# A change to a kernel

A Trainium2 kernel in raw Bass. Each change is traced through the code before it is run; then its result is given, and at the end why.

## The inputs

From the reference program:

~~~python
D_MODEL = 1024
BATCH = 1
SEQ = 512
DEPTH = 1
RET_HEADS = 4
RET_DK = 128
RET_DV = 256
RET_CHUNK = 128
ROPE_BASE = 10000.0
ATT_PATTERNS = ((128, 1), (512, 4), (2048, 16))
ATT_GROUPS = 3
ATT_HEADS_PER_GROUP = 4
ATT_HEADS = ATT_GROUPS * ATT_HEADS_PER_GROUP
ATT_DH = 128
ATT_QBLOCK = 128
REL_BUCKETS = 32
REL_MAX_EXACT = REL_BUCKETS // 2
REL_MAX_DIST = 2048
N_EXPERTS = 32
TOP_K = 4
D_EXPERT = D_MODEL
SWIGLU_LIMIT = 7.0
SWIGLU_ALPHA = 1.702
MOE_BLOCK = 128
EPS = 1e-6
GN_EPS = 1e-5
RET_QK_W = RET_HEADS * RET_DK
RET_V_W = RET_HEADS * RET_DV
ATT_W = ATT_HEADS * ATT_DH
ATT_OUT_W = ATT_HEADS_PER_GROUP * ATT_DH
IN_SPLITS = (RET_QK_W, RET_QK_W, RET_V_W, RET_V_W, ATT_W, ATT_W, ATT_W, D_MODEL, D_MODEL)
IN_W = 9728
MIX_WIDTH = D_MODEL
DA_HEADS = 4
DA_QK_DIM = 64
DA_V_DIM = 2 * DA_QK_DIM
DA_WIDTH = DA_HEADS * DA_V_DIM
GLA_HEADS = 4
GLA_V_DIM = 64
GLA_K_DIM = GLA_V_DIM // 2
GLA_WIDTH = GLA_HEADS * GLA_V_DIM
GLA_GATE_RANK = 16
GLA_GATE_NORM = 16.0
def setup_inputs(seed=0):
    out = dict(first_inputs(seed))
    for name, value in second_inputs(seed + 1).items():
        if name != "x":
            out[name + "_2"] = value
    for name, value in third_inputs(seed + 2).items():
        if name != "x":
            out[name + "_3"] = value
    return out
def setup_inputs(seed=0):
    import zlib
    import numpy as np
    out = dict(_drawn_inputs(seed))
    spreads = {}
    factors = {'b_mlp1': 5.074,
     'b_mlp2': 5.02,
     'rwkv_k_k_3': 6.966,
     'rwkv_ln_w_3': 8.0,
     'rwkv_ln_b_3': 8.0,
     'norm_final_3': 2.692}
    for name, (base, spread) in spreads.items():
        noise = np.random.default_rng([zlib.crc32(name.encode()), seed]).standard_normal(out[name].shape)
        drawn = base * np.exp(spread * noise) if base else spread * noise
        out[name] = jnp.asarray(drawn.astype(out[name].dtype))
    for name, factor in factors.items():
        out[name] = (out[name] * factor).astype(out[name].dtype)
    return out
~~~

## The kernel

This version passes the check below. Parts that the changes do not touch are left out, as marked.

~~~python
import math
from contextlib import ExitStack
import numpy as np
import concourse.bass as bass
from concourse import mybir
F32 = mybir.dt.float32
F32R = mybir.dt.float32r
I32 = mybir.dt.int32
ALU = mybir.AluOpType
ACT = mybir.ActivationFunctionType
AX = mybir.AxisListType.X
P = 128
D = 1024
# ... lines 14 to 17 left out
SLOT = 2048
# ... lines 19 to 28 left out
SPLIT = ("ret", "gate_a", "ret_o", "att", "gate_b", "w_o", "b2_qkv", "b2_rest", "b2_out", "b2_up", "b2_down",
# ... lines 30 to 33 left out
    def add(self, stage, chunk):
        n = len(self.chunks)
        first, _ = self.span.get(stage, (n, n))
        self.span[stage] = (first, n + 1)
        self.chunks.append(chunk)
        self.slot_loads[n % RING] += len(chunk)
        self.landed_at.append(16 * self.slot_loads[n % RING])
# ... lines 41 to 47 left out
def whole(w):
    return [(512, 0, 512, w.rearrange("p (k n) -> p k n", n=512))]
def rows(w, k0, nk, c0, n=512):
    return [(n, 0, n, w[k0 * P:(k0 + nk) * P, c0:c0 + n].rearrange("(k p) n -> p k n", p=P))]
class Kit:
    def __init__(self, nc, ctx, A, out, stream):
        self.nc, self.ctx, self.A, self.out, self.stream, self.scoped = nc, ctx, A, out, stream, []
        self.ring = self.sb(ctx, "ring", [P, RING, SLOT])
# ... lines 56 to 102 left out
    def dve_link(self, ins):
        self.dve_order_n += 1
        ins.then_inc(self.dve_order, 1)
        self.nc.vector.wait_ge(self.dve_order, self.dve_order_n)
# ... lines 107 to 128 left out
def linear(K, stage, kind, src, per_unit, act=None, dve=None, act_runs_ahead=2):
# ... lines 130 to 193 left out
HALF = SLOT // 2
class SplitAhead:
    def __init__(self, K, n):
        self.K, self.nc = K, K.nc
# ... lines 198 to 230 left out
class SplitWeights(SplitAhead):
# ... lines 232 to 251 left out
    def rows(self, out, x, w, r0, nr, opens, closes):
        for k in range(nr):
            for a, b in ((0, 0), (1, 0), (0, 1)):
                ins = self.nc.tensor.matmul(out, x(a, r0 + k), w[:, b, k, :],
                                            start=(opens and r0 + k + a + b == 0),
                                            stop=(closes and r0 + k == KD - 1 and b == 1))
        return ins
# ... lines 259 to 283 left out
def linear_split(K, stage, kind, src, per_unit, act=None, dve=None, act_runs_ahead=2, paired=True):
# ... lines 285 to 400 left out
            @block.sync
            def _(sp):
                for key, v in vectors:
                    n = v.shape[0] // P
                    K.load(sp, raw[at[key]:at[key] + n, :], v.rearrange("(k p) -> k p", p=P))
            @block.tensor
            def _(pe):
                pe.wait_ge(K.loads, K.loads_n)
                nc.tensor.transpose(K.ps[:, 0, 0:r], raw[0:r, :], K.ident[0:r, 0:r]).then_inc(turned, 1)
            @block.vector
            def _(ve):
                ve.wait_ge(turned, 1)
                nc.vector.tensor_copy(cols[:, :], K.ps[:, 0, 0:r]).then_inc(copied, 1)
    return cols, at
def modulation(K, stage, c_cols, bias, gates, scale1, shift1, scale2, shift2, g1, g2):
    nc = K.nc
    first, last = K.stream.span[stage]
    sig_done, cs_done, evac = K.sem(f"{stage}_sig"), K.sem(f"{stage}_cs"), K.sem(f"{stage}_evac")
    copied, summed = K.sem(f"{stage}_copied"), K.sem(f"{stage}_summed")
    ahead = SplitAhead(K, last)
    with ExitStack() as ctx:
        sg = K.sb(ctx, f"{stage}_sg", [P, KD])
        cs = K.sb(ctx, f"{stage}_c", [P, KD, 32])
        parts = K.sb(ctx, f"{stage}_parts", [P, 2, 512])
        heads = K.sb(ctx, f"{stage}_heads", [P, P])
        cv = K.sb(ctx, f"{stage}_cv", [P, KD])
        brow = K.sb(ctx, f"{stage}_b", [P, 512])
        sel = K.sb(ctx, f"{stage}_sel", [P, 12, P])
        diag = K.sb(ctx, f"{stage}_diag", [P, 4, P])
        cols = K.sb(ctx, f"{stage}_cols", [P, 6, KD])
        with nc.Block() as block:
            @block.sync
            def _(sp):
                K.load(sp, brow[0:12, :], bias.rearrange("(s n) -> s n", n=512))
                if K.x_source is not None:
                    for n in range(RING):
                        K.issue(sp, n)
                    sp.dma_start(K.x[:, :, :], K.x_source).then_inc(K.x_loaded, 16)
                K.refill(sp, first, last)
                if K.x_source is not None:
                    sp.wait_ge(K.x_loaded, 16)
                    K.x_source = None
            @block.scalar
            def _(sc):
                nc.scalar.activation(sg[:, :], c_cols, ACT.Sigmoid).then_inc(sig_done, 1)
                for s in range(12):
                    sc.wait_ge(K.chunk_used, first + 2 * s + 2)
                    if s >= 2:
                        sc.wait_ge(summed, s - 1)
                    nc.scalar.activation(parts[:, s % 2, :], K.ps[:, s % 2, :], ACT.Copy).then_inc(copied, 1)
                ahead.high_ahead(sc)
            @block.gpsimd
            def _(po):
                ahead.low_ahead(po)
            @block.tensor
            def _(pe):
                pe.wait_ge(cs_done, 1)
                pe.wait_ge(K.loads, K.loads_n)
                def total(s):
                    if s >= 4:
                        pe.wait_ge(evac, s - 3)
                    out = K.ps[:, 4 + s % 4, :]
                    nc.tensor.matmul(out, sel[0:12, s, :], brow[0:12, :], start=True, stop=False)
                    pe.wait_ge(copied, s + 1)
                    nc.tensor.matmul(out, heads[:, :], parts[:, s % 2, :], start=False, stop=True).then_inc(summed, 1)
                for s in range(12):
                    if s >= 2:
                        pe.wait_ge(copied, s - 1)
                    for c in range(2):
                        n = first + 2 * s + c
                        K.wait_chunk(pe, n)
                        for k in range(4):
                            ins = nc.tensor.matmul(K.ps[32 * k:32 * k + 32, s % 2, :], cs[:, 4 * c + k, :],
                                                   K.slot(n)[:, k, :], start=(c == 0), stop=(c == 1))
                        ins.then_inc(K.chunk_used, 1)
                    if s:
                        total(s - 1)
                total(11)
            @block.vector
            def _(ve):
# ... lines 481 to 487 stand in the diff
                for s in range(12):
                    ve.wait_ge(summed, s + 1)
                    out, sec, half = K.ps[:, 4 + s % 4, :], s // 2, s % 2
                    if sec in (2, 5):
                        nc.vector.tensor_copy(gates[:, sec // 3, half * 512:(half + 1) * 512], out).then_inc(evac, 1)
                        continue
                    K.dve_link(nc.vector.tensor_tensor(diag[:, :, :], out.rearrange("p (k q) -> p k q", q=P),
                                                       K.ident[:, :].unsqueeze(1).to_broadcast([P, 4, P]), ALU.mult))
                    K.dve_link(nc.vector.tensor_reduce(cols[:, sec, half * 4:half * 4 + 4], diag[:, :, :], AX,
                                                       ALU.add))
                    nc.vector.tensor_copy(sg[:, 0:1], cols[:, sec, 0:1]).then_inc(evac, 1)
                for scale, shift, g, sec in ((scale1, shift1, g1, 0), (scale2, shift2, g2, 3)):
                    K.dve_link(nc.vector.tensor_copy(shift, cols[:, sec, :]))
                    K.dve_link(nc.vector.scalar_tensor_tensor(scale, cols[:, sec + 1, :], 1.0, g, ALU.add, ALU.mult))
def normalise(K, name, xn, scale, shift, dst):
    nc = K.nc
    squared, var, root, normed, turned = (K.sem(f"{name}_{s}") for s in ("squared", "var", "root", "normed", "turned"))
    with ExitStack() as ctx:
        ss = K.sb(ctx, f"{name}_ss", [P, NT])
        sd = K.sb(ctx, f"{name}_sd", [P, NT])
        with nc.Block() as block:
            @block.scalar
            def _(sc):
                for t in range(NT):
                    ins = nc.scalar.activation(xn[:, t, :], K.x[:, t, :], ACT.Square, accum_out=ss[:, t:t + 1])
                ins.then_inc(squared, 1)
                sc.wait_ge(var, 1)
                nc.scalar.activation(sd[:, :], ss[:, :], ACT.Sqrt).then_inc(root, 1)
                for k in range(0, KD, 2):
                    sc.wait_ge(turned, k + 1)
                    bias = shift[:, k:k + 1] if shift is not None else 0.0
                    nc.scalar.activation(dst[:, k, :], K.ps[:, k, :], ACT.Identity, scale=scale[:, k:k + 1], bias=bias)
            @block.vector
            def _(ve):
                ve.wait_ge(squared, 1)
                nc.vector.tensor_scalar(ss[:, :], ss[:, :], 1.0 / D, EPS, ALU.mult, ALU.add).then_inc(var, 1)
                ve.wait_ge(root, 1)
                K.dve_link(nc.vector.reciprocal(ss[:, :], sd[:, :]))
                for t in range(NT):
                    nc.vector.tensor_scalar(xn[:, t, :], K.x[:, t, :], ss[:, t:t + 1], None, ALU.mult)\
                        .then_inc(normed, 1)
                for k in range(1, KD, 2):
                    ve.wait_ge(turned, k + 1)
                    if shift is not None:
                        nc.vector.tensor_scalar(dst[:, k, :], K.ps[:, k, :], scale[:, k:k + 1], shift[:, k:k + 1],
                                                ALU.mult, ALU.add)
                    else:
                        nc.vector.tensor_scalar(dst[:, k, :], K.ps[:, k, :], scale[:, k:k + 1], None, ALU.mult)
            @block.tensor
            def _(pe):
                pe.wait_ge(normed, NT)
                for k in range(KD):
                    for t in range(NT):
                        ins = nc.tensor.transpose(K.ps[:, k, t * P:(t + 1) * P], xn[:, t, k * P:(k + 1) * P],
                                                  K.ident[:, :])
                    ins.then_inc(turned, 1)
def final_norm(K, name, gain, write_out):
    nc = K.nc
    squared, var, root, done = (K.sem(f"{name}_{s}") for s in ("squared", "var", "root", "done"))
    with ExitStack() as ctx:
        ss = K.sb(ctx, f"{name}_ss", [P, NT])
        sd = K.sb(ctx, f"{name}_sd", [P, NT])
        gb = K.sb(ctx, f"{name}_g", [P, D])
        junk = K.sb(ctx, f"{name}_junk", [P, D])
        with nc.Block() as block:
            @block.sync
            def _(sp):
                K.load(sp, gb[:, :], gain.rearrange("(a n) -> a n", a=1).partition_broadcast(P))
                if write_out:
                    for t in range(NT):
                        sp.wait_ge(done, t + 1)
                        K.store(sp, K.out[0, t * P:(t + 1) * P, :], K.x[:, t, :])
                    sp.wait_ge(K.stores, K.stores_n)
            @block.scalar
            def _(sc):
                for t in range(NT):
                    if t:
                        sc.wait_ge(squared, t)
                    nc.scalar.activation(junk[:, :], K.x[:, t, :], ACT.Square, accum_out=ss[:, t:t + 1])\
                        .then_inc(squared, 1)
                sc.wait_ge(var, 1)
                nc.scalar.activation(sd[:, :], ss[:, :], ACT.Sqrt).then_inc(root, 1)
            @block.vector
            def _(ve):
                ve.wait_ge(squared, NT)
                nc.vector.tensor_scalar(ss[:, :], ss[:, :], 1.0 / D, EPS, ALU.mult, ALU.add).then_inc(var, 1)
                ve.wait_ge(root, 1)
                ve.wait_ge(K.loads, K.loads_n)
                K.dve_link(nc.vector.reciprocal(ss[:, :], sd[:, :]))
                for t in range(NT):
                    nc.vector.scalar_tensor_tensor(K.x[:, t, :], K.x[:, t, :], ss[:, t:t + 1], gb[:, :],
                                                   ALU.mult, ALU.mult).then_inc(done, 1)
def add_residual(K, stage, src, per_unit, gate=None):
    nc = K.nc
    def dve(j, banks):
        x = K.x[:, :, j * 512:(j + 1) * 512]
        if gate is not None:
            g = gate[:, j * 512:(j + 1) * 512].unsqueeze(1).to_broadcast([P, NT, 512])
            K.dve_link(nc.vector.tensor_tensor(banks, banks, g, ALU.mult))
        return nc.vector.tensor_tensor(x, banks, x, ALU.add)
    linear_split(K, stage, "N", src, per_unit, dve=dve, paired=False)
RH, RDK, RDV = 4, 128, 256
AH, AG = 4, 3
RQ, RK_, RV, RG = 0, RH * RDK, 2 * RH * RDK, 2 * RH * RDK + RH * RDV
AQ = RG + RH * RDV
AK_ = AQ + AG * AH * P
AV = AK_ + AG * AH * P
GA = AV + AG * AH * P
GB = GA + D
# ... lines 597 to 606 stand in the diff
        st.add("ret", columns(w_in, (RG + h * RDV, RDV)))
    for i in range(4):
        st.add("gate_a", columns(w_in, (GA + 256 * i, 256)))
    for i in range(4):
        st.add("ret_o", columns(A["w_ret_o"][0], (256 * i, 256)))
    for h in range(AH):
        for g in range(AG):
            st.add("att", columns(w_in, (AQ + (g * AH + h) * P, P), (AK_ + (g * AH + h) * P, P)))
        st.add("att", columns(w_in, (AV + (AH + h) * P, P), (AV + (2 * AH + h) * P, P)))
        st.add("att", columns(w_in, (AV + h * P, P)))
    for i in range(4):
        st.add("gate_b", columns(w_in, (GB + 256 * i, 256)))
    for i in range(2):
        st.add("att_o", rows(A["w_att_o"][0], 0, 4, 512 * i))
    for j in range(2):
        for c in range(2):
            st.add("w_o", rows(A["w_o"][0], 4 * c, 4, 512 * j))
    for i in range(RING):
        st.add("moe", whole(A["w_experts"][0, i]))
def retention(K, pair, retT):
    nc, A = K.nc, K.A
    first, _ = K.stream.span["ret"]
    raw_done, rot_done, turn_done = K.sem("ret_raw"), K.sem("ret_rot"), K.sem("ret_turned")
    sc_done, mask_done, y_done = K.sem("ret_scores"), K.sem("ret_masked"), K.sem("ret_y")
    var_done, sd_done, ret_done = K.sem("ret_var"), K.sem("ret_sd"), K.sem("ret_normed")
    tr_done, out_done, g_done = K.sem("ret_transposed"), K.sem("ret_copied"), K.sem("ret_gated")
    with ExitStack() as ctx:
        cos = K.sb(ctx, "rope_cos", [P, S])
        sin = K.sb(ctx, "rope_sin", [P, S])
        rot = K.sb(ctx, "rope_rot", [P, P])
        decay = K.sb(ctx, "decay", [P, RH, NT, P])
        raw, qk, t1 = K.hT[:, 0:2, :], K.hT[:, 2:4, :], K.hT[:, 4:6, :]
        y = K.hT[:, 6:8, :].rearrange("p a (t n) -> p (a t) n", n=RDV)
        W = SplitWeights(K, "ret")
        v = K.sb(ctx, "ret_v", [P, NT, RDV])
        sg = K.sb(ctx, "ret_sg", [P, NT, RDV])
        pt = K.sb(ctx, "ret_pt", [P, NT, S])
        stats = K.sb(ctx, "ret_stats", [P, NT, 6])
        mv = K.sb(ctx, "ret_mv", [P, NT, 2])
        sd = K.sb(ctx, "ret_sdv", [P, NT])
        ps = K.ps
        with nc.Block() as block:
            @block.sync
            def _(sp):
                for dst, key in ((cos, "k_cos"), (sin, "k_sin"), (rot, "k_rot")):
                    K.load(sp, dst[:, :], A[key])
                K.load(sp, decay[:, :, :, :], A["k_decay"])
                K.refill(sp, first, first + 3 * RH)
            @block.tensor
            def _(pe):
                pe.wait_ge(K.loads, K.loads_n)
                for h in range(RH):
                    n = first + 3 * h
                    if h:
                        pe.wait_ge(out_done, h)
                    W.tiles(pe, n, pair, ps[:, 0:2, :])
                    if h:
                        pe.wait_ge(ret_done, h)
                    for c in (1, 2):
                        for r0, nr, place in W.halves[n + c]:
                            w = W.ready(pe, n + c, place)
                            for t in range(NT):
                                out = ps[:, 2 + 2 * c + t // 2, (t % 2) * 256:(t % 2) * 256 + 256]
                                ins = W.rows(out, lambda a, k: pair[:, a, k, t * P:(t + 1) * P], w, r0, nr, t % 2 == 0, t % 2 == 1)
                            W.used(ins, place)
                    pe.wait_ge(raw_done, 2 * h + 1)
                    for i in range(2):
                        ins = nc.tensor.matmul(ps[:, 2 + i, :], rot[:, :], raw[:, i, :], start=True, stop=True)
                    ins.then_inc(turn_done, 1)
                    pe.wait_ge(rot_done, h + 1)
                    for j in range(NT):
                        ins = nc.tensor.matmul(ps[:, j, j * P:], qk[:, 1, j * P:(j + 1) * P], qk[:, 0, j * P:],
                                               start=True, stop=True)
                        ins.then_inc(sc_done, 1)
                    pe.wait_ge(raw_done, 2 * h + 2)
                    pe.wait_ge(mask_done, NT * (h + 1))
                    for i in range(NT):
                        for j in range(i + 1):
                            ins = nc.tensor.matmul(ps[:, 4 + i // 2, (i % 2) * 256:(i % 2) * 256 + 256],
                                                   pt[:, j, i * P:(i + 1) * P], v[:, j, :],
# ... lines 687 to 772 left out
def bias_tables(K, name, rel, hot_dram, jobs, heads):
# ... lines 774 to 777 left out
    with ExitStack() as ctx:
        rb = K.sb(ctx, f"{name}_rel", [33, heads])
        rbb = K.sb(ctx, f"{name}_relb", [33, heads, P])
        hot = K.sb(ctx, f"{name}_hot", [33, hot_dram.shape[1]])
        row = K.sb(ctx, f"{name}_rowb", [P, 2, 1024])
        with nc.Block() as block:
# ... lines 784 to 799 left out
            def _(ve):
# ... lines 801 to 803 left out
                nc.vector.tensor_copy(rbb[:, :, :], rb[:, :].unsqueeze(2).to_broadcast([33, heads, P]))\
# ... lines 805 to 823 left out
def dilated(K, pair, attT, T0, T12):
# ... lines 825 to 831 left out
    with ExitStack() as ctx:
# ... lines 833 to 840 left out
        with nc.Block() as block:
# ... lines 842 to 845 left out
            def _(pe):
# ... lines 847 to 860 left out
                for h in range(AH):
# ... lines 862 to 866 left out
                    for r0, nr, place in W.halves[n + 3]:
                        w = W.ready(pe, n + 3, place)
                        for t in range(NT):
                            out = ps[:, 6 + t // 2, (t % 2) * 256:(t % 2) * 256 + 256]
                            ins = W.rows(out, lambda a, k: pair[:, a, k, t::4], w, r0, nr, t % 2 == 0, t % 2 == 1)
                        W.used(ins, place)
                    pe.wait_ge(proj, 5 * h + 1)
                    for r0, nr, place in W.halves[n + 4]:
                        w = W.ready(pe, n + 4, place)
                        for t in range(NT):
                            ins = W.rows(ps[:, 0, t * P:(t + 1) * P], lambda a, k: pair[:, a, k, t * P:(t + 1) * P],
# ... lines 878 to 977 left out
    A = K.A
# ... lines 979 to 1108 left out
ROWS = S + P
class Experts:
    def __init__(self, K, bufs):
        self.K, self.nc, self.B = K, K.nc, bufs
# ... lines 1113 to 1254 left out
    def pool_keep(self, po, u):
# ... lines 1256 to 1258 left out
        self.nc.gpsimd.tensor_copy(self.B["rows"][:, :], self.B["source"][:, :]).then_inc(self.kept, 1)
    def pool_aim(self, po, u):
# ... lines 1261 to 1263 left out
        self.nc.gpsimd.tensor_copy(self.B["target"][:, :], self.B["rows"][:, :]).then_inc(self.aimed, 1)
# ... lines 1265 to 1370 left out
def mixture(K, posm, gate, gsplit, units, rows, gates_f):
    nc, A, ring = K.nc, K.A, K.stream
    first, last = ring.span["moe"]
    unit_e, unit_f, unit_at, unit_last = units
    h_rows, y_rows = rows
    assert last - first == RING and 12 % RING == 0 and PER % HALVES == 0 and PER % 6 == 0
    loads0, after = K.loads_n, SplitAhead(K, last)
    with ExitStack() as ctx:
# ... lines 1379 to 1383 left out
        B = {"ps_posm": table[:, 0:NT * EXPERTS].rearrange("p (t e) -> p t e", e=EXPERTS),
# ... lines 1385 to 1392 left out
             "rows": sb("rows", [P, 1], I32), "target": sb("target", [P, 1], I32), "xg": sb("xg", [P, D]), "xe": sb("xe", [P, 2, KD, CAP], F32R),
# ... lines 1394 to 1523 left out
def block1(K):
    nc, A = K.nc, K.A
    with ExitStack() as ctx:
        gates = K.sb(ctx, "b1_gates", [P, 2, D])
        mods = K.sb(ctx, "b1_mods", [P, 4, KD])
        cols, at = load_columns(K, "b1_cols", [("c", A["c"][0]), ("g_mix", A["g_mix"][0]), ("g_ffn", A["g_ffn"][0])], ctx)
        col = lambda key, n: cols[:, at[key]:at[key] + n]
        modulation(K, "mod1", col("c", KD), A["b_ada"][0], gates, mods[:, 0, :], mods[:, 1, :], mods[:, 2, :],
                   mods[:, 3, :], col("g_mix", KD), col("g_ffn", KD))
        with nc.sbuf_tensor("b1_xn", [P, NT, D], F32) as xn:
            normalise(K, "b1_norm", xn, mods[:, 0, :], mods[:, 1, :], K.hT)
        with nc.sbuf_tensor("b1_merged", [P, KD, S], F32) as merged:
            with nc.sbuf_tensor("b1_pair", [P, 2, KD, S], F32R) as pair:
# ... lines 1537 to 1545 left out
                with nc.sbuf_tensor("b1_attT", [P, AH, S], F32) as attT:
                    with ExitStack() as tables:
# ... lines 1548 to 1552 left out
                        bias_tables(K, "b1_bias", A["rel_bias"], A["k_hot1"], jobs, AG * AH)
# ... lines 1554 to 1562 left out
            add_residual(K, "w_o", merged, 2, gate=gates[:, 0, :])
        with ExitStack() as mctx:
# ... lines 1565 to 1570 left out
            rows = [nc.dram_tensor(f"moe_{s}_rows", (ROWS, D), F32, kind="Internal").ap() for s in ("h", "y")]
            with nc.sbuf_tensor("b1_xn2", [P, NT, D], F32) as xn:
                normalise(K, "b1_norm2", xn, mods[:, 2, :], mods[:, 3, :], K.hT)
                route(K, A["w_router"][0], A["b_router"][0], posm, gate, gsplit, units, xn, rows[0])
            mixture(K, posm, gate, gsplit, units, rows, gates[:, 1, :])
# ... lines 1576 to 1612 left out
def plan_ffn(st, name, w_gate, gate0, w_up, up0, w_down):
# ... lines 1614 to 1616 left out
    for j in range(2):
        for k in range(0, FFN_T, 4):
            st.add(f"{name}_down", rows(w_down, k, min(4, FFN_T - k), 512 * j))
def plan_block2(st, A):
    w = A["w_in_2"][0]
    for c0 in (C2_Q, C2_K, C2_V):
        for c in range(2):
            st.add("b2_qkv", rows(w, 4 * c, 4, c0))
# ... lines 1625 to 1627 left out
    for j in range(2):
        for c in range(2):
            st.add("b2_out", rows(A["w_out_2"][0], 4 * c, 4, 512 * j))
    plan_ffn(st, "b2", A["w_gate_2"][0], 0, A["w_up_2"][0], 0, A["w_down_2"][0])
def group_norm(K, name, view, groups, width, eps, centre=False):
# ... lines 1633 to 1656 left out
def turn_tiles(K, name, sources, dests, scale=None):
# ... lines 1658 to 1761 left out
    nc, ps, A = K.nc, K.ps, K.A
# ... lines 1763 to 1782 left out
        st = K.sb(ctx, "gla_st", [P, 8, GH * GDV])
# ... lines 1784 to 1912 left out
    nc, ps, A = K.nc, K.ps, K.A
# ... lines 1914 to 1960 left out
    nc, A = K.nc, K.A
# ... lines 1962 to 1997 left out
                    ve.wait_ge(K.chunk_used, first + 1)
                    nc.vector.tensor_copy(glrT[:, :], K.ps[0:16, 0, :])
            with ExitStack() as da:
                group_norm(K, "b2_qkn", qk[:, :, :, :].rearrange("p a t (h d) -> p (a t h) d", d=DQK), 64, DQK, EPS)
                gq = K.sb(da, "b2_gq", [P, 2])
                lv = K.sb(da, "b2_lv", [P, 4, DQK])
                lp = K.sb(da, "b2_lp", [P, 2, DQK])
                ls = K.sb(da, "b2_ls", [P, 2])
                neg_lam = K.sb(da, "b2_neg_lam", [P, 1])
                lsum, lexp = K.sem("b2_lam_sum"), K.sem("b2_lam_exp")
                with nc.Block() as block:
                    @block.sync
                    def _(sp):
                        for i, key in enumerate(("q_norm_g_2", "k_norm_g_2")):
                            for m in range(2):
                                K.load(sp, gq[m * DQK:(m + 1) * DQK, i:i + 1],
                                       A[key][0].rearrange("(p a) -> p a", a=1))
                        K.load(sp, lv[:, :, :].rearrange("p a n -> p (a n)"),
                               A["lambda_vecs_2"].rearrange("o a n -> o (a n)").partition_broadcast(P))
                    @block.vector
                    def _(ve):
                        ve.wait_ge(K.loads, K.loads_n)
                        K.dve_link(nc.vector.scalar_tensor_tensor(gq[:, 0:1], gq[:, 0:1], float(DQK) ** -0.5,
                                                                  gq[:, 1:2], ALU.mult, ALU.mult))
                        K.dve_link(nc.vector.tensor_tensor(lp[:, :, :], lv[:, 0:4:2, :], lv[:, 1:4:2, :], ALU.mult))
                        nc.vector.tensor_reduce(ls[:, :], lp[:, :, :], AX, ALU.add).then_inc(lsum, 1)
                        ve.wait_ge(lexp, 1)
                        K.dve_link(nc.vector.tensor_tensor(neg_lam[:, :], ls[:, 1:2], ls[:, 0:1], ALU.subtract))
                        K.dve_link(nc.vector.tensor_scalar(neg_lam[:, :], neg_lam[:, :], LAM_INIT, None, ALU.subtract))
                    @block.scalar
                    def _(sc):
                        sc.wait_ge(lsum, 1)
                        nc.scalar.activation(ls[:, :], ls[:, :], ACT.Exp).then_inc(lexp, 1)
                TB = K.sb(da, "b2_TB", [P, DH, S])
                bias_tables(K, "b2_bias", A["rel_bias_2"], A["k_hot2"],
                            [(h, 0, 640, 1, 127, TB[:, h, :]) for h in range(DH)], DH)
                qkT = K.sb(da, "b2_qkT", [P, 2, DH, S])
                turn_tiles(K, "b2_qkT",
                           [(lambda t, i=i: qk[:, i // DH, t, (i % DH) * P:(i % DH + 1) * P]) for i in range(2 * DH)],
                           [qkT[:, i // DH, i % DH, :] for i in range(2 * DH)],
                           scale=lambda i: gq[:, 0:1] if i < DH else None)
                diff_attention(K, "da", qkT[:, 0, :, :], qkT[:, 1, :, :], v, TB, neg_lam[:, :], qk[:, 0, :, :])
            a_out = qk[:, 0, :, :]
            group_norm(K, "b2_subln", a_out.rearrange("p t (h d) -> p (t h) d", d=DV), NT * DH, DV, EPS)
            with nc.sbuf_tensor("b2_sg", [P, DV], F32) as sg:
                with nc.Block() as block:
                    @block.sync
                    def _(sp):
                        K.load(sp, sg[:, :], A["da_subln_g_2"][0].rearrange("(a n) -> a n", a=1).partition_broadcast(P))
                    @block.vector
                    def _(ve):
                        ve.wait_ge(K.loads, K.loads_n)
                        K.dve_link(nc.vector.tensor_scalar(sg[:, :], sg[:, :], 1.0 - LAM_INIT, None, ALU.mult))
                        o = a_out.rearrange("p t (h d) -> p (t h) d", d=DV)
                        K.dve_link(nc.vector.tensor_tensor(o, o, sg[:, :].unsqueeze(1).to_broadcast([P, NT * DH, DV]),
                                                           ALU.mult))
            with nc.sbuf_tensor("b2_bout", [P, NT, 256], F32) as b_out:
                gla(K, glrT, rest[:, 0, :, :], rest[:, 1, :, :], rest[:, 2, :, :], b_out)
                turn_tiles(K, "b2_mixT",
                           [(lambda t, i=i: a_out[:, t, i * P:(i + 1) * P]) for i in range(4)] +
                           [(lambda t, i=i: b_out[:, t, i * P:(i + 1) * P]) for i in range(2)],
                           [mixedT[:, i, :] for i in range(6)])
            pooling(K, rest[:, 3, :, :], cols[:, at["pool"]:at["pool"] + 2], mixedT)
            add_residual(K, "b2_out", mixedT, 2)
        with nc.sbuf_tensor("b2_xn2", [P, NT, D], F32) as xn:
            normalise(K, "b2_norm2", xn, cols[:, at["g2"]:at["g2"] + KD], None, K.hT)
        with nc.sbuf_tensor("b2_ffT", [P, FFN_T, S], F32) as ffT:
            with nc.sbuf_tensor("b2_hpair", [P, 2, KD, S], F32R) as pair:
                split_rows(K, "b2_hpair", K.hT, pair)
                swiglu_up(K, "b2_up", pair, ffT)
            add_residual(K, "b2_down", ffT, 6)
HD = 64
C3_FQ, C3_FK, C3_FV, C3_FF = 0, 256, 512, 768
C3_RW = 772
C3_MQ, C3_MK, C3_MV = 2564, 2820, 3076
RW_T = 4
RW_H = 8
CT = P // RWKV_C
DECAY_SCALE = -math.exp(-0.5)
GN_EPS_3 = 64e-5
# ... lines 2078 to 2086 stand in the diff
        st.add("b3_v", columns(w, (c0, 256)))
    st.add("b3_f", columns(w, (C3_FF, 4)))
    for i in range(7):
        st.add("b3_rw", columns(w, (C3_RW + 256 * i, 256)))
    for j in range(2):
        for c in range(2):
            st.add("b3_out", rows(A["w_out_3"][0], 4 * c, 4, 512 * j))
    plan_ffn(st, "b3", A["w_up_3"][0], 0, A["w_up_3"][0], FFN, A["w_down_3"][0])
def forget_sums(K, fcols, neg_f):
    nc, ps, A = K.nc, K.ps, K.A
    absd, expd, lnd, spread, summed = (K.sem(f"ff_{n}") for n in "abs exp ln spread sum".split())
    with ExitStack() as ctx:
        fb = K.sb(ctx, "ff_b", [P, 4])
        tri = K.sb(ctx, "ff_tri", [P, P])
        az = K.sb(ctx, "ff_az", [P, NT, 4])
        lfb = K.sb(ctx, "ff_lfb", [P, NT, 4, P])
        with nc.Block() as block:
            @block.sync
            def _(sp):
                K.load(sp, fb[:, :], A["fox_f_bias_3"][0].rearrange("(a n) -> a n", a=1).partition_broadcast(P))
                K.load(sp, tri[:, :], A["k_upto"])
            @block.vector
            def _(ve):
                ve.wait_ge(K.loads, K.loads_n)
                K.dve_link(nc.vector.tensor_tensor(fcols[:, :, :], fcols[:, :, :],
                                                   fb[:, :].unsqueeze(1).to_broadcast([P, NT, 4]), ALU.add))
                nc.vector.scalar_tensor_tensor(az[:, :, :], fcols[:, :, :], -1.0, fcols[:, :, :], ALU.mult, ALU.max)\
                    .then_inc(absd, 1)
                K.dve_link(nc.vector.tensor_scalar(fcols[:, :, :], fcols[:, :, :], 0.0, None, ALU.min))
                ve.wait_ge(lnd, 1)
                K.dve_link(nc.vector.tensor_tensor(fcols[:, :, :], az[:, :, :], fcols[:, :, :], ALU.subtract))
                nc.vector.tensor_copy(lfb[:, :, :, :].rearrange("p t h n -> p (t h) n"),
                                      fcols[:, :, :].rearrange("p t h -> p (t h)").unsqueeze(2)
                                      .to_broadcast([P, NT * 4, P])).then_inc(spread, 1)
                ve.wait_ge(summed, 1)
                nc.vector.tensor_copy(neg_f, ps[:, 0:4, :])
            @block.scalar
            def _(sc):
                sc.wait_ge(absd, 1)
                nc.scalar.activation(az[:, :, :], az[:, :, :], ACT.Exp, scale=-1.0).then_inc(expd, 1)
                sc.wait_ge(expd, 1)
                nc.scalar.activation(az[:, :, :], az[:, :, :], ACT.Ln, bias=1.0).then_inc(lnd, 1)
            @block.tensor
            def _(pe):
                pe.wait_ge(spread, 1)
                for h in range(4):
                    for s in range(NT):
                        for t in range(s + 1):
                            ins = nc.tensor.matmul(ps[:, h, s * P:(s + 1) * P], lfb[:, t, h, :],
                                                   tri[:, :] if t == s else K.ones[:, :], start=(t == 0), stop=(t == s))
                ins.then_inc(summed, 1)
def causal_attention(K, qkT, v, neg_f, y):
    nc, ps, A = K.nc, K.ps, K.A
    scores, biased, diag, maxed, softmax, turned, pT_ready, av, stored = (
        K.sem(f"ca_{n}") for n in "scores biased diag maxed softmax turned pT av stored".split())
    U = 4 * NT
    with ExitStack() as ctx:
        s = K.sb(ctx, "ca_s", [P, 2, 2, S])
        pT = K.sb(ctx, "ca_pTs", [P, 2, S])
        nm = K.sb(ctx, "ca_nm", [P, 2, 2])
        l = K.sb(ctx, "ca_l", [P, 2, 2])
        mask = K.sb(ctx, "ca_mask", [P, P])
        with nc.Block() as block:
            @block.sync
            def _(sp):
                K.load(sp, mask[:, :], A["k_future"])
            @block.tensor
            def _(pe):
                def score(u):
                    g, i = u // NT, u % NT
                    q, k = 4 * (g // 2) + g % 2, 4 * (g // 2) + 2 + g % 2
                    if u >= 2:
                        pe.wait_ge(biased, u - 1)
                    for m in range(2):
                        r = slice(m * HD, (m + 1) * HD)
                        ins = nc.tensor.matmul(ps[:, 2 * (u % 2) + m, 0:(i + 1) * P], qkT[r, q, i * P:(i + 1) * P],
                                               qkT[r, k, 0:(i + 1) * P], start=True, stop=True)
                    ins.then_inc(scores, 1)
                score(0)
                for u in range(U):
# ... lines 2167 to 2254 left out
    nc, ps, A = K.nc, K.ps, K.A
# ... lines 2256 to 2364 left out
    nc, ps, A = K.nc, K.ps, K.A
# ... lines 2366 to 2388 left out
        st = K.sb(ctx, "rs_st", [P, CT + 1, RW_T, HD])
# ... lines 2390 to 2598 left out
def rwkv_finish(K, y, sgT, vtok, bonus):
    nc, ps, A = K.nc, K.ps, K.A
    group_norm(K, "rw_gn", y[:, :, :].rearrange("p t (h d) -> p (t h) d", d=HD), NT * RW_H, HD, GN_EPS_3, centre=True)
    gated = K.sem("rf_gate")
    with ExitStack() as ctx:
        g2 = K.sb(ctx, "rf_g2", [P, 512])
        lw = K.sb(ctx, "rf_lw", [P, 2, 512])
        with nc.Block() as block:
# ... lines 2607 to 2618 left out
            def _(ve):
# ... lines 2620 to 2623 left out
                heads = lambda a: a[:, :, :].rearrange("p t (h d) -> p (t h) d", d=HD)
                K.dve_link(nc.vector.tensor_tensor(heads(vtok), heads(vtok),
# ... lines 2626 to 2701 left out
def block3(K):
    nc, A = K.nc, K.A
    with ExitStack() as ctx:
        gates = K.sb(ctx, "b3_gates", [P, 2, D])
        mods = K.sb(ctx, "b3_mods", [P, 4, KD])
        names = [("c", "c_3"), ("g1", "norm_mix_3"), ("g2", "norm_ffn_3"), ("mu", "rwkv_mu_3"), ("w0", "rwkv_w0_3"),
# ... lines 2708 to 2711 left out
        modulation(K, "mod3", col("c", KD), A["b_mod_3"][0], gates, mods[:, 0, :], mods[:, 1, :], mods[:, 2, :],
# ... lines 2713 to 2755 left out
        with ExitStack() as ffn:
            ffT = K.sb(ffn, "b3_ffT", [P, FFN_T, S])
            cw01, _ = load_columns(K, "b3_cw01", [("0", A["conv_w_3"][0, 0]), ("1", A["conv_w_3"][0, 1])], ffn)
            cw2b, _ = load_columns(K, "b3_cw2b", [("2", A["conv_w_3"][0, 2]), ("b", A["conv_b_3"][0])], ffn)
            n = 2 * FFN_T
            with nc.sbuf_tensor("b3_hpair", [P, 2, KD, S], F32R) as pair:
                split_rows(K, "b3_hpair", K.hT, pair)
                conv_up(K, "b3_up", pair, lambda j: (cw01, cw2b)[j // 2][:, (j % 2) * n:(j % 2 + 1) * n], ffT)
            add_residual(K, "b3_down", ffT, 6, gate=gates[:, 1, :])
    final_norm(K, "b3_final", A["norm_final_3"], True)
def t5_bucket(dist, max_dist):
    exact = 16
    d = np.maximum(dist, 1).astype(np.float32)
    large = exact + (np.log(d / np.float32(exact)) / np.float32(math.log(max_dist / exact)) * np.float32(16))\
        .astype(np.int32)
    return np.where(dist < exact, dist, np.minimum(large, 31))
def hot_rows(dist, valid, max_dist):
    out = np.zeros((33, len(dist)), np.float32)
    b = t5_bucket(np.maximum(dist, 0), max_dist)
    for i in range(len(dist)):
        out[b[i] if valid[i] else 32, i] = 1.0
    return out
def shape_constants():
    c = {"k_ident": np.eye(P, dtype=np.float32)}
    half = RDK // 2
    inv = np.float32(10000.0) ** (-np.arange(half, dtype=np.float32) / np.float32(half))
    ang = np.arange(S, dtype=np.float32)[None, :] * inv[:, None]
    c["k_cos"] = np.concatenate([np.cos(ang)] * 2).astype(np.float32)
    c["k_sin"] = np.concatenate([np.sin(ang)] * 2).astype(np.float32)
    rot = np.zeros((P, P), np.float32)
    rot[np.arange(half) + half, np.arange(half)] = -1.0
    rot[np.arange(half), np.arange(half) + half] = 1.0
    c["k_rot"] = rot
    log_g = np.log1p(-np.exp2(-5.0 - np.arange(RH, dtype=np.float64)))
    p, f = np.arange(P)[:, None], np.arange(P)[None, :]
    dist = np.stack([128 * t + f - p for t in range(NT)], 1)
    c["k_decay"] = np.stack([np.where(dist >= 0, np.exp(np.maximum(dist, 0) * g), 0.0) * RDK ** -0.5 for g in log_g],
                            1).astype(np.float32)
    q = np.arange(1024)
    hot = [hot_rows(511 - q, (511 - q >= 0) & (511 - q <= 128), 2048)]
    q = np.arange(256)
    hot.append(hot_rows(4 * (127 - q), 127 - q >= 0, 2048))
    hot.append(hot_rows(4 * (127 - q), (127 - q >= 0) & ((127 - q) % 4 == 0), 2048))
    c["k_hot1"] = np.concatenate(hot, 1)
    c["k_before"] = (p < f).astype(np.float32)
    spans = S // CAP - 1
    ids = np.stack([np.repeat(np.arange(EXPERTS), spans), np.tile(CAP * (1 + np.arange(spans)), EXPERTS)])
    c["k_spans"] = np.broadcast_to(ids.astype(np.float32), (P, 2, EXPERTS * spans)).copy()
    c["k_iota"] = np.broadcast_to(np.arange(CAP, dtype=np.float32), (P, CAP)).copy()
    tok, slot = np.arange(S).reshape(NT, P).T, np.arange(P)
    c["k_from_end"] = (tok - S).astype(np.float32)
    c["k_slots"] = np.stack([-S - slot, 0 * slot, 0 * slot, 0 * slot, 0 * slot, slot % EXPERTS, 0 * slot, 0 * slot], 1)\
        .astype(np.float32)
    q = np.arange(640)
    c["k_hot2"] = hot_rows(511 - q, 511 - q >= 0, 128)
    same = p // GC == f // GC
    c["k_gla_tri"] = np.stack([same & (p <= f), same], 1).astype(np.float32)
    c["k_gla_heads"] = (p // GDK == np.arange(GH * GDV)[None, :] // GDV).astype(np.float32)
    bands = []
    for win in WINDOWS:
        inside = (f - p >= 0) & (f - p < win)
        eye = (p == f).astype(np.float32)
        head = inside / np.minimum(f + 1, win).astype(np.float32) - eye
        before = ((f + P - p) < win) / np.float32(win)
        bands.append(np.stack([head, inside / np.float32(win) - eye, before], 1))
    c["k_pool"] = np.stack(bands, 1).astype(np.float32)
    c["k_upto"] = (p <= f).astype(np.float32)
    c["k_future"] = np.where(f > p, np.float32(NEG), np.float32(0.0)).astype(np.float32)
    c["k_same_head"] = (p // HD == f // HD).astype(np.float32)
    c["k_head_sel"] = (p // HD == np.arange(2)[None, :]).astype(np.float32)
    c["k_reset"] = np.broadcast_to((np.arange(S) % RWKV_C != 0).astype(np.float32), (P, S)).copy()
    c["k_id2"] = (p % HD == np.arange(HD)[None, :]).astype(np.float32)
    chunk = p // RWKV_C == f // RWKV_C
    def joins(n):
        return (p // (2 * n) == f // (2 * n)) & (p % (2 * n) >= n) & (f % (2 * n) < n)
    c["k_rwkv"] = np.stack([joins(1), chunk & (p < f), chunk & (p <= f)] + [joins(n).T for n in LEVELS] + [joins(1).T],
                           1).astype(np.float32)
    return c
def expert_layout(w1, b1, w2):
    w1 = w1[0].reshape(EXPERTS, 2, 4, P, 4, 256, 2).transpose(0, 4, 1, 3, 2, 6, 5).reshape(EXPERTS, 8, P, SLOT)
# ... lines 2836 to 2841 stand in the diff
        plan(stream, A)
    with ExitStack() as ctx:
        K = Kit(nc, ctx, A, out, stream)
        with nc.Block() as block:
            @block.sync
            def _(sp):
                K.load(sp, K.ident[:, :], A["k_ident"])
                sp.wait_ge(K.loads, K.loads_n)
            @block.vector
            def _(ve):
                nc.vector.memset(K.ones[:, :], 1.0)
        for run in RUNS:
            K.scope(run)
_OUT = (1, S, D)
def kernel(**inputs):
    import concourse.bacc as _bacc
# ... lines 2858 to 2864 stand in the diff
        A[name] = nc.dram_tensor(f"in_{name}", a.shape, mybir.dt.from_np(a.dtype), kind="ExternalInput").ap()
    out = nc.dram_tensor("out_0", _OUT, F32, kind="ExternalOutput").ap()
# ... lines 2867 to 2877 stand in the diff
PLANS = [plan_block1, plan_block2, plan_block3]
RUNS = [block1, block2, block3]
~~~

## The check

Each version is built for the chip and then run in the instruction-level simulator with its race detector on. The run must end, and the outputs must be finite and agree with the reference within bounds. A version can fail by a data race, a semaphore race, a deadlock, NaN or inf, wrong values, a read of memory that it has not written, or a refusal by the build. The simulator fills memory that was never written with NaN and refuses most reads of bytes that still belong to an earlier tile.

## Change 1, to the kernel above

~~~diff
--- before.py
+++ after.py
@@ -481,7 +481,7 @@
                 ve.wait_ge(sig_done, 1)
                 K.dve_link(nc.vector.tensor_tensor(cv[:, :], sg[:, :], c_cols, ALU.mult))
                 nc.vector.tensor_copy(sel[:, :, :], K.ident[:, 0:12].unsqueeze(2).to_broadcast([P, 12, P]))
-                K.dve_link(nc.vector.memset(heads[:, :], 0.0))
+                nc.vector.memset(heads[:, :], 0.0)
                 for g in range(4):
                     nc.vector.memset(heads[32 * g:32 * g + 1, :], 1.0)
                 nc.vector.tensor_copy(cs[:, :, :], cv[:, :].unsqueeze(2).to_broadcast([P, KD, 32])).then_inc(cs_done, 1)
@@ -597,10 +597,9 @@
 T0W = 4 * P + 3
 T12W = 2 * P
 def plan_block1(st, A):
-    w_ada, w_in = A["w_ada"][0], A["w_in"][0]
-    for s in range(12):
-        for c in range(2):
-            st.add("mod1", rows(w_ada, 4 * c, 4, 512 * s))
+    w_in = A["w_in"][0]
+    for n in range(24):
+        st.add("mod1", whole(A["w_mod1"][n]))
     for h in range(RH):
         st.add("ret", columns(w_in, (RQ + h * RDK, RDK), (RK_ + h * RDK, RDK)))
         st.add("ret", columns(w_in, (RV + h * RDV, RDV)))
@@ -2078,9 +2077,8 @@
 LEVELS = (2, 4, 8, 16)
 def plan_block3(st, A):
     w = A["w_in_3"][0]
-    for s in range(12):
-        for c in range(2):
-            st.add("mod3", rows(A["w_mod_3"][0], 4 * c, 4, 512 * s))
+    for n in range(24):
+        st.add("mod3", whole(A["w_mod3"][n]))
     for c0 in (C3_FQ, C3_FK, C3_MQ, C3_MK):
         st.add("b3_qk", columns(w, (c0, 256)))
     for c0 in (C3_FV, C3_MV):
@@ -2836,6 +2834,8 @@
     w2 = w2[0].reshape(EXPERTS, 4, 2, P, 2, 512).transpose(0, 1, 3, 4, 2, 5).reshape(EXPERTS, 4, P, SLOT)
     b1 = b1[0].reshape(EXPERTS, 4, 256, 2).transpose(0, 1, 3, 2).reshape(EXPERTS, 2 * D)
     return {"w_experts": np.concatenate([w1, w2], 1), "b_experts": b1}
+def modulation_layout(w):
+    return w[0].reshape(2, 4, P, 12, 512).transpose(3, 0, 2, 1, 4).reshape(24, P, SLOT)
 def build(nc, A, out):
     stream = Stream()
     for plan in PLANS:
@@ -2858,7 +2858,9 @@
     from concourse.bass_utils import run_bass_kernel_spmd as _run
     nc = _bacc.Bacc("TRN2", target_bir_lowering=False, num_devices=1)
     arrays, A = {}, {}
-    packed = expert_layout(*(np.asarray(inputs[k]) for k in ("w_mlp1", "b_mlp1", "w_mlp2")))
+    packed = {"w_mod1": modulation_layout(np.asarray(inputs["w_ada"])),
+              "w_mod3": modulation_layout(np.asarray(inputs["w_mod_3"]))}
+    packed |= expert_layout(*(np.asarray(inputs[k]) for k in ("w_mlp1", "b_mlp1", "w_mlp2")))
     for name, a in {**{k: inputs[k] for k in INPUTS}, **packed, **shape_constants()}.items():
         a = np.ascontiguousarray(a)
         arrays[f"in_{name}"] = a
@@ -2867,11 +2869,11 @@
     build(nc, A, out)
     r = _run(nc, [arrays], core_ids=[0])
     return r.results[0]["out_0"]
-INPUTS = ["x", "c", "w_ada", "b_ada", "g_mix", "w_in", "rel_bias", "w_ret_o", "w_att_o", "w_o", "g_ffn",
+INPUTS = ["x", "c", "b_ada", "g_mix", "w_in", "rel_bias", "w_ret_o", "w_att_o", "w_o", "g_ffn",
           "w_router", "b_router", "b_mlp2", "g_final", "attn_norm_g_2", "w_in_2",
           "q_norm_g_2", "k_norm_g_2", "lambda_vecs_2", "da_subln_g_2", "rel_bias_2", "gla_gate_w_2",
           "gla_gate_b_2", "gla_norm_g_2", "pool_w_2", "pool_scale_2", "w_out_2", "ffn_norm_g_2", "w_gate_2",
-          "w_up_2", "w_down_2", "c_3", "w_mod_3", "b_mod_3", "norm_mix_3", "w_in_3", "fox_f_bias_3",
+          "w_up_2", "w_down_2", "c_3", "b_mod_3", "norm_mix_3", "w_in_3", "fox_f_bias_3",
           "rwkv_mu_3", "rwkv_w0_3", "rwkv_w2_3", "rwkv_a0_3", "rwkv_a2_3", "rwkv_g2_3", "rwkv_k_k_3",
           "rwkv_k_a_3", "rwkv_r_k_3", "rwkv_ln_w_3", "rwkv_ln_b_3", "w_out_3", "norm_ffn_3", "w_up_3",
           "conv_w_3", "conv_b_3", "w_down_3", "norm_final_3"]
~~~

### Trace

1. The hunks in order.
 - Hunk 1, `modulation`, vector block: `K.dve_link(nc.vector.memset(heads[:, :], 0.0))` becomes a bare `nc.vector.memset(heads[:, :], 0.0)`. It touches SBUF `heads` [P, P], semaphore `K.dve_order` and counter `dve_order_n`.
 - Hunk 2, `plan_block1`: 24 "mod1" chunks now come from `whole(A["w_mod1"][n])`; `w_ada` is dropped.
 - Hunk 3, `plan_block3`: the same for "mod3" with `A["w_mod3"][n]`.
 - Hunk 4: new host function `modulation_layout`.
 - Hunk 5, `kernel`: `packed` gains `w_mod1` and `w_mod3`, then merges `expert_layout`.
 - Hunk 6, `INPUTS`: `w_ada` and `w_mod_3` are removed.

2. Hunk 1, the writes. The vector queue now issues, in order: tensor_tensor into `cv` (linked), tensor_copy into `sel` (no semaphore), memset of `heads[:, :]` to 0.0 (no semaphore), then for g = 0..3 memset of `heads[32 * g:32 * g + 1, :]` to 1.0, that is partitions 0, 32, 64 and 96, all 128 columns, then tensor_copy into `cs` with `.then_inc(cs_done, 1)`.
 Each 1.0 memset overwrites bytes that the 0.0 memset has just written: a write after write on one engine. In the old code `dve_link` put `ins.then_inc(self.dve_order, 1)` on the memset and `wait_ge(self.dve_order, self.dve_order_n)` behind it, so the 1.0 writes began only after the zeros had landed.

3. Does anything still order the two writes? The links before them wait for the `cv` product only. Between the 0.0 memset and the g = 0 memset there is no wait and no increment. The first wait after them is `ve.wait_ge(summed, s + 1)` at s = 0, far behind. So no semaphore orders the pair.

4. Does the engine order them by itself? The Trainium skill's VectorE page calls ACT/DVE strict FIFO on its queue, and says the next op does not start until the 8-stage pipe empties. The same page says this DRAIN is a start-to-start gap and not a data-visibility fence, with a same-engine read-after-write measured stale. That measurement concerns a read after a write. For two writes, both go through the same write path in one in-order pipe, and the first has more elements before the second's first write. The memset of 128 columns streams 128 elements per lane, and the second memset's element 0 enters after those.

5. The checker's view: does it flag same-engine write after write? The kernel's own code gives evidence to compare. In `modulation` for s = 2 with `sec` = 1, `diag` is written again by the linked tensor_tensor, behind a link on the reduce that read it. `nc.vector.tensor_copy(sg[:, 0:1], cols[:, sec, 0:1]).then_inc(evac, 1)` writes `sg[:, 0:1]` at s = 0, and at s = 1 the same `sg[:, 0:1]` is written again. Between them lie two `dve_link` waits at s = 1, on later instructions of the same queue: `dve_order` reached by an instruction that follows the copy. Under in-order completion this covers the earlier copy. So that pair shows nothing about unlinked neighbours.

6. Other unlinked same-engine write pairs in printed lines. In `normalise`, `tensor_scalar(xn[:, t, :], ...)` writes different tiles per t. In `forget_sums`, `az` is written by the vector engine and `fcols` rewritten through a link: `scalar_tensor_tensor(az...)` reads `fcols`, and the following linked `tensor_scalar(fcols[:, :, :], fcols...)` overwrites `fcols` with no wait between them. That is an unlinked write after read on VectorE, tolerated by the passing code. It is not a write after write. In the `modulation` copies, `parts[:, s % 2, :]` is written by ScalarE at s and again at s + 2. Before the second, `sc.wait_ge(summed, s - 1)` at s = 2 needs `summed` ≥ 1, which follows `copied` ≥ 1, so it is ordered too.
 In `normalise`, the ScalarE Square writes `xn[:, t, :]` and the VectorE later rewrites it through `squared` and `root`. Each overlapping write pair examined carries a semaphore path, and the old code took care to link exactly this memset while leaving the `sel` copy and the four 1.0 memsets bare.

7. The consumer side. `pe.wait_ge(cs_done, 1)` precedes `matmul(out, heads[:, :], parts...)`. `cs_done` sits on the `cs` copy, the last of the group. In the old code the four 1.0 memsets already relied on that later increment covering earlier instructions in the queue, as does `sel`. So completion in order on this engine is relied on for a cross-engine reader. The 0.0 memset is earlier in the same queue and is covered by the same increment. The reader gains no new exposure.
 The `cs` copy reads `cv`, whose own link is kept: `K.dve_link(nc.vector.tensor_tensor(cv...))` waits before `sel` is issued.

8. What the in-order reading gives for the pair. If an increment on instruction N covers writes of N-1, writes of N-1 land no later than those of N. That closes the values: partitions 0, 32, 64 and 96 end at 1.0 and the rest at 0.0. It does not close the detector, which asks for an ordering between two overlapping accesses. The 0.0 memset writes 128 elements, and the g = 0 memset starts with its predecessor possibly still writing, by the fence warning of step 4. The skill does not say that a write after write on VectorE is safe without a semaphore; Bass lists same-engine waits as "often required (deep pipelines)".

9. Counter effects of hunk 1. `dve_order_n` is raised in Python once per call, together with the `then_inc`; dropping a call drops both. Every later wait uses the new smaller count, so no wait is short or over. No deadlock comes from here.

10. Hunks 2 and 3, shapes. Old chunk: `rows(w, 4c, 4, 512s)` gives `(512, 0, 512, [P, 4, 512])` with element [p, k, n] = w[(4c + k)·128 + p, 512s + n]. New: `whole` takes [P, 2048] and rearranges `(k n)` with n=512 to [P, 4, 512], the same tuple form, one piece per chunk. `slot_loads` grows by `len(chunk)` = 1 as before, and `landed_at` is unchanged. The count of 24 chunks equals 12·2.

11. Hunk 4, index order. `w[0]` is [1024, 6144]. 6144 = 12·512 and 1024 = 2·4·128. reshape(2, 4, P, 12, 512) has axes c, k, p, s, n. transpose(3, 0, 2, 1, 4) gives s, c, p, k, n. reshape(24, P, 2048) puts index 2s + c first and k·512 + n last.
 First trip n = 0: s = 0, c = 0. Middle n = 13: s = 6, c = 1, rows 512..1023, columns 3072..3583. Last n = 23: s = 11, c = 1, columns 5632..6143. The tensor engine takes `n = first + 2 * s + c` and `cs[:, 4 * c + k, :]` against `K.slot(n)[:, k, :]`, which matches.

12. Hunks 5 and 6, names. `A[name]` is filled from the merged dict, which holds `w_mod1` and `w_mod3` before `build` runs `plan(stream, A)`. `|=` keeps `w_experts` and `b_experts`. `w_ada` and `w_mod_3` are read from `inputs` directly, not through `INPUTS`. No printed line still reads `A["w_ada"]` or `A["w_mod_3"]`. Dtype stays that of the inputs, as before.

13. Weighing. The layout change closes at steps 10 to 12. What remains is the write-after-write on `heads`: the 0.0 memset over all partitions and the 1.0 memset on partition 0, next to each other with no semaphore between. It is met on every schedule, in the first stage of block 1. The values would probably come out right, so the likelier first failure is the race detector reporting two unordered writes to `heads`. The doubt is whether in-order VectorE writes satisfy it, as the covering increment of step 7 suggests.

Verdict before the run: it fails with a data race (chance of passing: 27 in 100).

### Result

The version failed with a data race.

~~~text
RaceCondition: Single-core race (core 0)
WRITE(mod1_heads) without proper synchronization with prior op WRITE(mod1_heads) which is DVE instruction #5, but this WRITE is only synchronized with DVE instructions through #3.
Prior Instruction I-387 : DVE Memset out=[dt.float32@mod1_heads_set:[[128, 128], [1, 128]]] mode=Const constant=0 
Current Instruction I-388 : DVE Memset out=[dt.float32@mod1_heads_set:[[128, 1], [1, 128]]] mode=Const constant=1065353216 
~~~

## Trying a fix

Steps 2, 3 and 13 found it: I-387 is the 0.0 memset of `mod1_heads`, DVE instruction #5, and I-388 is the g = 0 memset of 1.0 (constant 1065353216), synchronized only through #3. The link that hunk 1 dropped has to return between them.

~~~diff
--- before.py
+++ after.py
@@ -482,5 +482,5 @@
                 K.dve_link(nc.vector.tensor_tensor(cv[:, :], sg[:, :], c_cols, ALU.mult))
                 nc.vector.tensor_copy(sel[:, :, :], K.ident[:, 0:12].unsqueeze(2).to_broadcast([P, 12, P]))
-                nc.vector.memset(heads[:, :], 0.0)
+                K.dve_link(nc.vector.memset(heads[:, :], 0.0))
                 for g in range(4):
                     nc.vector.memset(heads[32 * g:32 * g + 1, :], 1.0)
~~~

The wait behind the 0.0 memset puts its completion before all four 1.0 memsets, in both `mod1` and `mod3`, and the count is raised with its increment, so nothing can hang. These lines stood so in the passing version. The remaining risk is the new weight layout, which the race hid until now; its index order, its one piece per chunk and its names agree with the old chunks by steps 10 to 12. Chance of passing: 95 in 100.

The patched version passed the check.

The run confirms that the wait behind the zero memset orders the writes to `heads`, and that the new chunk layout gives values within bounds. The patch cures the fault. It gives up one part of the change, the bare zero memset, and keeps the layout hunks. The layout hunks were tested only together; the patched version was not run on a chip.

## Why change 1 failed

The rule comes from the message: of two overlapping writes on VectorE, the second needs a wait or an explicit drain before it that covers the first. Before the change, the `dve_link` on the zero memset supplied that wait.

Harm on a chip is not settled. The Trainium skill's VectorE page says that the next Vector op does not start until the pipe empties, but also that a next op that is not held starts earlier, and that this gap is no visibility fence. Its stale measurements are reads after writes.

The trace in hindsight. Steps 2 and 3 decided it and hold, and step 13 named the pair.

Step 4 is false where it says "The Trainium skill's VectorE page calls ACT/DVE strict FIFO": the strict FIFO statement stands on the skill's TensorE and PSUM pages.

Step 8 goes too far where it says "That closes the values". A later increment that covers both writes shows that both have landed by then, and not which of them landed last on the shared bytes.

The failing run settles the doubt of steps 5 and 8: the detector does object to an unlinked write after write on VectorE. The layout closure of steps 10 to 12 is supported by the patched version, which keeps the new chunks and passes. The same function runs for "mod3", so that call would have the same race; the failing run stopped at "mod1" and did not show it.

To carry over. When a change removes a same-engine link from a Vector write, check whether later instructions of that engine read or write overlapping bytes before a wait that covers the write: the Vector queue's order does not satisfy the race detector, even when a later increment covers both writes for another engine.
